# A change to a kernel

A Trainium2 kernel in raw Bass. Each change is traced through the code before it is run; then its result is given, and at the end why.

## The inputs

From the reference program:

~~~python
D_MODEL = 1024
BATCH = 1
SEQ = 512
DEPTH = 4
DEC_BATCH = 8
DEC_SEQ = 1
PAST_LEN = 512
PAGE_SIZE = 128
N_MIXERS = 3
N_RET_LAYERS = (DEPTH + 2) // 3
N_POOL_LAYERS = (DEPTH + 1) // 3
N_DSA_LAYERS = DEPTH // 3
RET_HEADS = 4
RET_KEY_DIM = D_MODEL // RET_HEADS
RET_VAL_DIM = 2 * RET_KEY_DIM
RET_CHUNK = 128
RET_IN = 2 * RET_HEADS * RET_KEY_DIM + 2 * RET_HEADS * RET_VAL_DIM
POOL_WINDOWS = (2, 4, 8, 16)
POOL_GROUP_DIM = D_MODEL // len(POOL_WINDOWS)
POOL_HIST = max(POOL_WINDOWS) - 1
ATTN_HEADS = 8
ATTN_HEAD_DIM = D_MODEL // ATTN_HEADS
IDX_HEADS = 4
IDX_DIM = 64
IDX_SCALE = (IDX_HEADS ** -0.5) * (IDX_DIM ** -0.5)
TOPK_MAX = 256
DSA_Q_BLOCK = 16
DSA_IN = 3 * D_MODEL + IDX_HEADS * IDX_DIM + IDX_DIM + IDX_HEADS
FFN_DIM = -(-8 * D_MODEL // (3 * 256)) * 256
ROPE_THETA = 10000.0
LN_EPS = 1e-5
DEEPNORM_ALPHA = (2.0 * DEPTH) ** 0.25
DEEPNORM_BETA = (8.0 * DEPTH) ** -0.25
kernel_name = "hybrid_retention_pool_dsa_decoder_step"
def setup_inputs(seed: int = 0) -> dict:
    key = jax.random.key(seed)
    ks = jax.random.split(key, 24)
    n_pages = PAST_LEN // PAGE_SIZE
    n_used = DEC_BATCH * n_pages
    n_phys = n_used + (n_used + 3) // 4
    def nrm(k, shape, scale):
        return jax.random.normal(k, shape, F32) * scale
    hv = RET_HEADS * RET_VAL_DIM
    return {
        "x_prompt": nrm(ks[0], (BATCH, SEQ, D_MODEL), 1.0),
        "x_sample": nrm(ks[1], (DEC_BATCH, DEC_SEQ, D_MODEL), 1.0),
        "state_ret": nrm(ks[2], (N_RET_LAYERS, DEC_BATCH, RET_HEADS, RET_KEY_DIM, RET_VAL_DIM), 0.5),
        "state_pool": nrm(ks[3], (N_POOL_LAYERS, DEC_BATCH, POOL_HIST, D_MODEL), 1.0),
        "cache_k": nrm(ks[4], (N_DSA_LAYERS, n_phys, PAGE_SIZE, ATTN_HEADS, ATTN_HEAD_DIM), 1.0),
        "cache_v": nrm(ks[5], (N_DSA_LAYERS, n_phys, PAGE_SIZE, ATTN_HEADS, ATTN_HEAD_DIM), 1.0),
        "cache_kidx": nrm(ks[6], (N_DSA_LAYERS, n_phys, PAGE_SIZE, IDX_DIM), 1.0),
        "page_table": jax.random.permutation(ks[7], n_phys)[:n_used].reshape(DEC_BATCH, n_pages).astype(jnp.int32),
        "ret_w_in": nrm(ks[8], (N_RET_LAYERS, D_MODEL, RET_IN), D_MODEL ** -0.5),
        "ret_norm_g": 1.0 + nrm(ks[9], (N_RET_LAYERS, hv), 0.02),
        "ret_w_out": nrm(ks[10], (N_RET_LAYERS, hv, D_MODEL), hv ** -0.5 * DEEPNORM_BETA),
        "pool_w_grp": nrm(ks[11], (N_POOL_LAYERS, len(POOL_WINDOWS), POOL_GROUP_DIM, POOL_GROUP_DIM),
                          POOL_GROUP_DIM ** -0.5 * DEEPNORM_BETA),
        "pool_scale": 1.0 + nrm(ks[12], (N_POOL_LAYERS, D_MODEL), 0.02),
        "dsa_w_in": nrm(ks[13], (N_DSA_LAYERS, D_MODEL, DSA_IN), D_MODEL ** -0.5),
        "dsa_w_out": nrm(ks[14], (N_DSA_LAYERS, D_MODEL, D_MODEL), D_MODEL ** -0.5 * DEEPNORM_BETA),
        "ffn_w_in": nrm(ks[15], (DEPTH, D_MODEL, 2 * FFN_DIM), D_MODEL ** -0.5),
        "ffn_w_out": nrm(ks[16], (DEPTH, FFN_DIM, D_MODEL), FFN_DIM ** -0.5 * DEEPNORM_BETA),
        "ln_g": 1.0 + nrm(ks[17], (DEPTH, 2, D_MODEL), 0.02),
        "ln_b": nrm(ks[18], (DEPTH, 2, D_MODEL), 0.02),
    }
def setup_inputs(seed=0):
    import zlib
    import numpy as np
    out = dict(_drawn_inputs(seed))
    spreads = {}
    factors = {'ret_norm_g': 8.0, 'pool_scale': 8.0}
    for name, (base, spread) in spreads.items():
        noise = np.random.default_rng([zlib.crc32(name.encode()), seed]).standard_normal(out[name].shape)
        drawn = base * np.exp(spread * noise) if base else spread * noise
        out[name] = __import__('jax').numpy.asarray(drawn.astype(out[name].dtype))
    for name, factor in factors.items():
        out[name] = (out[name] * factor).astype(out[name].dtype)
    return out
~~~

## The kernel

This version passes the check below. Parts that the changes do not touch are left out, as marked.

~~~python
from contextlib import ExitStack
import numpy as np
import concourse.bass as bass
from concourse import mybir
P = 128
D = 1024
DC = D // P
SEQ = 512
NB = 8
T = SEQ + NB
HALF = T // 2
QT = SEQ // P
# ... lines 13 to 15 left out
RH, RK, RV = 4, 256, 512
KC, VC = RK // P, RV // P
WINDOWS = (2, 4, 8, 16)
HIST = 15
# ... lines 20 to 30 left out
ASCALE = float(AD) ** -0.5
# ... lines 32 to 40 left out
for _l, _kind in enumerate(("ret", "pool", "dsa", "ret")):
# ... lines 42 to 47 left out
    STAGES += [(f"norm{_l}a", 1, 0), (f"up{_l}a", FA // 2, 4), (f"down{_l}a", 1, 8),
               (f"up{_l}b", FB // 2, 4), (f"down{_l}b", 1, 8), (f"norm{_l}b", 1, 0)]
STAGES += [("end", 1, 0)]
RET = dict(
    raw_qk=4, raw_v=4, sil_g=4, qk_hi=2, kn_hi=4, v_hi=5, att_hi=4, st_sc=8, sf_cp=2, gate_hi=5,
    rope=8, qs=4, qk_lo=2, kn_lo=4, v_lo=5, att_m=4, att_lo=4, sg_n=4, s_new=16, o_bn=5, o_ag=5, o_n=5,
    gate_m=5, gate_lo=5, z_add=8, sn_cp=1,
    rs_e=5, rs_p=5, kt=2, vt=5, att=4, o_mm=4, vb=8, so_mm=4, sf_mm=2, ot=5,
    head_in=48, sf_out=16, st_in0=32, st_in1=32, st_in2=32, st_in3=32,
# ... lines 57 to 62 stand in the diff
                  w_hi=0, w_lo=0, mm=0, w_in0=0, w_in1=0, w_in2=0, w_in3=0),
    "ret": RET,
# ... lines 65 to 72 stand in the diff
    "q": dict(pick=96, bias=4, d_raw=8, rot=8, d_rope=24, q_hi=8, q_lo=8, qs_cp=8,
              qi_t=2, qi_c=2, qm=13, prodi=1, ki_w=1, wcol=1, kx_t=8, kx_c=8, kx_mm=8, rel=2,
              lw=1, sc_mm=1, sc_cp=2, base=4),
    "kv": dict(d_raw=4, rot=2, d_rope=6, qa_h=2, qa_l=2, k_hi=2, k_lo=2, ks_cp=4, kk_tp=2, vv_tp=2, kn_cp=4, vn_cp=4,
               vv_hi=2, vv_lo=2, kv_out=128, s_mm=8, s_sc=8, nmx=8, p_exp=8, p_rc=8, p_n=8, p_tp=8, p_hi=8, p_lo=8,
               pv=2, o_hi=2, o_lo=2),
    "past": dict(sp_pick=48, row=10, row_t=1, row_c=1, b64_mm=1, b64=2, qc=8, kmm=8, kr_v=8, pz=1, s64=1, pr=1,
                 sm=2, smx=2, sm_e=1, sm_n=2, pt_t=1, dg=1, pc=1, ov=1, om=1, oh=1, osum=2, o_hi=1, o_lo=1,
                 **{f"kp_in{b}": 32 for b in range(8)}),
# ... lines 82 to 93 stand in the diff
        return name[:-1] + "_" + name[-1]
    return name
RET_UNITS = []
# ... lines 97 to 103 left out
class Marks:
    def __init__(self, nc, ctx):
        names = sorted({n for per in PER.values() for n in per} - set(SHARED))
        self.sem = {n: ctx.enter_context(nc.semaphore(n)) for n in names}
        self.sem.update({n: self.sem[by] for n, by in SHARED.items()})
        self.first, self.unit0, self.where = {}, {}, {}
        count, unit = dict.fromkeys(names, 0), 0
        for stage, passes, units in STAGES:
# ... lines 112 to 120 left out
    def here(self, stage, i=0):
        per, first = self.per(stage), self.first[stage]
        def at(name, k):
            name = SHARED.get(name, name)
            return self.sem[name], i * per.get(name, 0) + (first[name] + k)
# ... lines 126 to 132 left out
    def next_unit(self, stage, i, k, ahead):
# ... lines 134 to 142 left out
        while k >= units and kind_of(stage) != "ret":
# ... lines 144 to 154 left out
def passes(eng, n, first=0):
    if first:
        yield 0
    if n > 1:
# ... lines 159 to 165 stand in the diff
    return "sums" + stage[3:]
LAG = 3
EARLY = 4
# ... lines 169 to 180 left out
def trunk(nc, A, O):
    with ExitStack() as ctx:
        marks = Marks(nc, ctx)
        S = marks.sem
        V, C, G, M = nc.vector, nc.scalar, nc.gpsimd, nc.tensor
# ... lines 186 to 188 left out
        x_h = sb("x_h", [P, DC, T], F32R)
        x_l = sb("x_l", [P, DC, T], F32R)
# ... lines 191 to 193 left out
        rr = sb("rr", [P, 13984], F32R)
        wf = sb("wf", [P, 11924])
        rtab = sb("rtab", [P, 2, T])
        ident = sb("ident", [P, P])
# ... lines 198 to 204 left out
        ps = ctx.enter_context(nc.psum_tensor("ps", [P, 8, 512], F32))
# ... lines 206 to 210 left out
        sq, ln_e = view(wf, 2080, 2, T), view(wf, 2080, DC, T)
# ... lines 212 to 221 left out
        def normed(t):
# ... lines 223 to 231 left out
        ve, rs, mhalf = tiny[:, 40:45], tiny[:, 45:50], tiny[:, 50:51]
        lve, lrs = tiny[:, 51:56], tiny[:, 56:61]
        hist, inv, tail = wf[:, 6240:7264], wf[:, 7264:7328], wf[:, 7328:8352]
# ... lines 235 to 240 stand in the diff
        pe_ = view(wf, 3624, 2, SEQ)
        dtab, itab = view(wf, 6240, 2, T), view(wf, 7280, 2, T)
        bias, sc = wf[:, 8320:9600], wf[:, 9600:10752]
# ... lines 244 to 246 left out
        qi_h, qi_l = view(rr, 8320, 2, T), view(rr, 9360, 2, T)
        ki_h, ki_l = rr[:, 10400:10920], rr[:, 10920:11440]
        q_h, q_l = view(rr, 0, AH, T), view(rr, AH * T, AH, T)
        qa_h, qa_l, ka_h, ka_l = (rr[:, 8320 + n * T:8840 + n * T] for n in range(4))
        va_h, va_l = view(rr, 10400, QT, P), view(rr, 10912, QT, P)
        p_h, p_l = view(rr, 11424, 2, SEQ), view(rr, 12448, 2, SEQ)
# ... lines 253 to 260 left out
        scs, rel = wf[0:NB, 7280:7793], wf[0:32, 7796:8309]
# ... lines 262 to 264 left out
        lw, fold, expand = dsx[0:32, 608:616], dsx[0:32, 616:624], dsx[0:NB, 624:688]
        wcol = dsx[0:32, 688:689]
        base_i, base_f, base = (dsx[0:NB, 692 + 4 * n:696 + 4 * n] for n in range(3))
        idx_u, row, part = (wf[0:NB, 4660 + P * n:4660 + P * (n + 1)] for n in range(3))
# ... lines 269 to 280 left out
        def weights(stage, i, k):
            layer = int("".join(ch for ch in stage if ch.isdigit()))
            kind = kind_of(stage)
            if kind == "ret":
                if k < 12:
                    w = A["ret_w_in"][layer // 3].rearrange("(c p) n -> p c n", p=P)
                    part, c = [(0, k), (1, k - 2), (2, k - 4), (3, k - 8)][(k >= 2) + (k >= 4) + (k >= 8)]
# ... lines 288 to 336 left out
        def split_hi(act, stage, i, k):
            n, m = slot_of(stage, i, k), columns(stage, i, k)
            if kind_of(stage) == "ret":
                turn = (marks.unit(stage, i, k) // 4 + 1) * 16
            else:
                turn = (i * (marks.where[stage][1] // 4) + ((marks.unit0[stage] + k) // 4 + 1)) * 16
# ... lines 343 to 356 left out
        def multiply(pe, stage, i, k, rhs_h, rhs_l, cs, part=None):
            n = slot_of(stage, i, k)
            part = part or range(cs)
# ... lines 360 to 462 left out
        def _(pool):
# ... lines 464 to 538 left out
            def pool_out(stage):
                at = marks.here(stage)
                pool.wait_ge(*at("tail_cp", 2))
                pool.dma_start(O[4][0, 0], tail[0:HIST, :]).then_inc(S["pl_out"], 16)
                pool.dma_start(O[5][0, :, HIST - 1], tail[HIST:HIST + NB, :]).then_inc(S["pl_out"], 16)
                pool.dma_start(O[5][0, :, 0:HIST - 1], A["state_pool"][0][:, 1:HIST]).then_inc(S["pl_out"], 16)
# ... lines 545 to 578 left out
            def index_pages(stage):
                at = marks.here(stage)
                pool.wait_ge(S["pages_in"], 16)
                pool.wait_ge(*at("x_lo", 0))
# ... lines 583 to 595 left out
                    gather(at, "cache_v", b, 1)
            def table_back(stage):
                pool.wait_ge(*marks.here("past" + stage[4:])("ov", 1))
# ... lines 599 to 605 stand in the diff
                        load_tables("idx2")
                elif kind_of(stage) == "pool":
                    pool_out(stage)
                elif kind_of(stage) == "idx":
                    index_pages(stage)
                    kidx_out(stage)
                elif kind_of(stage) == "kv":
                    kv_out(stage, n)
                elif kind_of(stage) == "past":
                    past(stage)
                elif kind_of(stage) == "proj":
                    table_back(stage)
                elif kind_of(stage) == "ret":
                    last = "start" if stage == "ret0" else f"norm{int(stage[3:]) - 1}b"
                    pool.wait_ge(*marks.here(last)("x_lo", DC))
                    ret(stage)
        @block.scalar
        def _(act):
            def x_hi(at, c, ready):
                act.wait_ge(*at(ready, (c + 1) * (2 if ready == "x_t" else 1)))
                C.activation(x_h[:, c, :], x[:, c, :], ACT.Copy).then_inc(S["x_hi"], 1)
            def start(stage):
                at = marks.here(stage)
                act.wait_ge(*at("x_in", 48))
                C.activation(ident_r[:], ident[:], ACT.Copy).then_inc(S["idr"], 1)
# ... lines 631 to 634 left out
            def ret(stage):
                at0 = marks.here(stage)
                act.wait_ge(*at0("x_lo", 0))
                act.wait_ge(*at0("x_hi", 0))
                C.activation(x[:], x[:], ACT.Copy, scale=ALPHA).then_inc(S["xs"], 1)
                def before_gates(i):
# ... lines 641 to 646 left out
                    def raw_qk(n):
                        if i:
                            act.wait_ge(*marks.here(stage, i - 1)("ot", n + 1))
                        C.activation(halves(raw[:, n]), acc[slot_of(stage, i, n) % 2], ACT.Copy,
                                     scale=1.0 if n < 2 else RK ** -0.5).then_inc(S["raw_qk"], 1)
# ... lines 652 to 659 left out
                    def kn_hi(t):
                        act.wait_ge(*at("kt", t // 2 + 1))
                        C.activation(kn_h[:, t], ps[:, 4 + t // 2, (t % 2) * RK:(t % 2 + 1) * RK], ACT.Copy,
                                     scale=hc(i, t, t + 1)).then_inc(S["kn_hi"], 1)
# ... lines 664 to 670 left out
                    def att_hi(t):
# ... lines 672 to 678 left out
                    def gate_hi(i, t):
# ... lines 680 to 687 left out
                    def tail(n):
# ... lines 689 to 744 left out
                    if i == RH - 1:
# ... lines 746 to 749 left out
                        gate_hi(i, 4)
                def project(i):
                    last = i == RH - 1
                    for k in range(12, 20):
                        if k == 19 and last:
# ... lines 755 to 758 left out
                        if 12 < k < 19 and last:
# ... lines 760 to 763 left out
            def square(at, at_z, m):
                act.wait_ge(*at_z("z_add", m + 1))
                if m >= 2:
                    act.wait_ge(*at("sum_q", m - 1))
# ... lines 768 to 783 stand in the diff
                    for m in range(2):
                        if g:
                            act.wait_ge(*at("z_add", 2 * g - 1 + m))
                        C.activation(halves(ysc[:, m]), acc[m], ACT.Copy, scale=headc[:, 2 * g + m:2 * g + m + 1]
                                     ).then_inc(S["y_sc"], 1)
# ... lines 789 to 794 left out
            def index(stage):
                at = marks.here(stage)
                for k in range(4):
# ... lines 798 to 801 left out
                    if k < 3:
                        act.wait_ge(*at("d_rope", 3 * k + 3))
                        C.activation(qi_h[:, k, :] if k < 2 else ki_h, d_f[:, k % 2], ACT.Copy).then_inc(S["d_hi"], 1)
                act.wait_ge(*at("wi_tp", 1))
                C.activation(wi, view(ps[:, 6], 0, QT, P)[:, :, P - IH:P], ACT.Copy, scale=ISCALE).then_inc(S["ki_cp"], 1)
                C.activation(wi_s[0:NB, :], ps[0:NB, 7, P - IH:P], ACT.Copy, scale=ISCALE).then_inc(S["ki_cp"], 1)
# ... lines 808 to 815 left out
            def queries(stage):
                at = marks.here(stage)
                def point(n):
# ... lines 819 to 824 left out
                    elif n == 3:
                        act.wait_ge(*at("ki_w", 1))
                        C.activation(wcol, ps[0:32, 6, 301:302], ACT.Copy, scale=float(D)).then_inc(S["wcol"], 1)
                        C.activation(rel[:, PAST:PAST + 1], ps[0:32, 6, 300:301], ACT.Relu, scale=float(D)
                                     ).then_inc(S["rel"], 1)
                    elif 4 <= n < 4 + NB:
                        b = n - 4
                        act.wait_ge(*at("kx_t", b + 1))
                        C.activation(kiT[0:ID, b % 2], ps[0:ID, 7, :], ACT.Copy).then_inc(S["kx_c"], 1)
                    elif n == 13:
                        act.wait_ge(*at("kx_mm", NB))
                        C.activation(rel[:, 0:PAST], ps[0:32, 6, :], ACT.Relu).then_inc(S["rel"], 1)
# ... lines 837 to 891 left out
            def past(stage):
# ... lines 893 to 897 left out
                C.activation(sm, sm, ACT.Exp, bias=smc[:, 1:2], scale=ASCALE, accum_out=smc[:, 2:3]).then_inc(S["sm_e"], 1)
# ... lines 899 to 926 left out
            def last_norm(stage, which):
# ... lines 928 to 932 left out
                for c in range(DC):
                    act.wait_ge(*at("ln_e", c + 1))
                    col = which * DC + c
                    C.activation(x[:, c, :], ln_e[:, c], ACT.Identity, scale=lncol[:, 0, col:col + 1],
                                 bias=lncol[:, 1, col:col + 1]).then_inc(S["x_n"], 1)
# ... lines 938 to 942 left out
            def norm(stage, which):
# ... lines 944 to 946 left out
                for c in range(DC):
                    act.wait_ge(*at("ln_e", c + 1))
                    col = which * DC + c
# ... lines 950 to 956 stand in the diff
                        affine(x).then_inc(S["x_n"], 1)
                        x_hi(at, c, "x_n")
            for stage, n, units in STAGES:
                kind = kind_of(stage)
# ... lines 961 to 973 left out
                elif kind == "past":
                    past(stage)
                elif kind in ("up_a", "up_b"):
# ... lines 977 to 990 stand in the diff
                                ).then_inc(S["x_lo"], 1)
            def start(stage):
                at = marks.here(stage)
                for name, head_start in HEAD_START.items():
                    dve.sem_inc(S[name], head_start)
                for c in range(DC):
# ... lines 997 to 999 left out
                    if c:
                        x_lo(at, c - 1)
                x_lo(at, DC - 1)
                for k in range(2):
                    split_lo(dve, *marks.next_unit(next(s for s, _, u in STAGES if u), 0, 0, k))
            def add_up(at, m):
# ... lines 1006 to 1011 left out
                V.tensor_tensor(sum_s, sum_s, x[:, m, :], ALU.add).then_inc(S["sum_s"], 1)
                dve.wait_ge(*at("sq", m + 1))
                dve.wait_ge(*at("sum_q", m))
                V.tensor_tensor(sum_q, sum_q, sq[:, m % 2], ALU.add).then_inc(S["sum_q"], 1)
            def ret(stage):
# ... lines 1017 to 1019 left out
                def before_gates(i):
                    at = marks.here(stage, i)
                    def rope(n):
# ... lines 1023 to 1028 left out
                        V.tensor_tensor(f, two, cos, ALU.mult).then_inc(S["rope"], 1)
                        dve.wait_ge(*at("rope", 4 * n + 1))
                        V.tensor_tensor(two, two, sin, ALU.mult).then_inc(S["rope"], 1)
                        dve.wait_ge(*at("rope", 4 * n + 2))
                        V.tensor_tensor(f[:, 0], f[:, 0], two[:, 1], ALU.subtract).then_inc(S["rope"], 1)
                        V.tensor_tensor(f[:, 1], f[:, 1], two[:, 0], ALU.add).then_inc(S["rope"], 1)
                    def qk_lo(n):
                        dve.wait_ge(*at("qk_hi", n + 1))
                        V.tensor_tensor(qk_l[:, 2 * n:2 * n + 2], (q_f, k_f)[n],
                                        qk_h[:, 2 * n:2 * n + 2].bitcast(F32), ALU.subtract).then_inc(S["qk_lo"], 1)
# ... lines 1039 to 1059 left out
                    def att_lo(t):
# ... lines 1061 to 1093 left out
                    def gate_lo(i, t):
# ... lines 1095 to 1107 left out
                    def tail(n):
# ... lines 1109 to 1138 left out
                            V.tensor_copy(own, new_q[:, :, j]).then_inc(S["qs"], 1)
# ... lines 1140 to 1207 left out
                def project(i):
                    last = i == RH - 1
                    for k in range(12, 20):
                        dve.wait_ge(*unit_mark("mm", stage, i, k))
                        V.tensor_tensor(halves(x[:, k - 12]), acc[slot_of(stage, i, k) % 2], halves(x[:, k - 12]), ALU.add
                                        ).then_inc(S["z_add"], 1)
                        if not (last and k == 19):
                            split_next(split_lo, dve, stage, i, k)
                        if last:
                            dve.wait_ge(*marks.here(stage, i)("z_add", k - 11))
# ... lines 1218 to 1221 left out
            def pooling(stage):
                at = marks.here(stage)
                done = [0]
                def win_op(wait, issue):
                    if wait:
                        dve.wait_ge(*at("win", wait))
                    issue().then_inc(S["win"], 1)
                    done[0] += 1
                def residual(g):
                    if g == 0:
                        dve.wait_ge(*at("pl_tail", 2))
                    split_next(split_lo, dve, stage, 0, g)
                    for m in range(2):
                        dve.wait_ge(*at("y_sc", 2 * g + m + 1))
                        V.scalar_tensor_tensor(x[:, 2 * g + m], x[:, 2 * g + m], ALPHA, ysc[:, m], ALU.mult, ALU.add
                                               ).then_inc(S["z_add"], 1)
                        dve.wait_ge(*at("z_add", 2 * g + m + 1))
                        add_up(at, 2 * g + m)
                dve.wait_ge(*at("pl_in", 48))
                dve.wait_ge(*at("x_n", 0))
# ... lines 1242 to 1261 stand in the diff
                        win_op(0, lambda: V.tensor_reduce(dd[:, c, SEQ:T], past[:, c, :, HIST - w + 1:HIST], AX.X, ALU.add))
                    n = done[0]
                    win_op(n, lambda: V.tensor_tensor(dd[:, :, 0:16], dd[:, :, 0:16], xs[:, :, 0:16], ALU.subtract))
                    win_op(0, lambda: V.tensor_tensor(dd[:, :, SEQ:T], dd[:, :, SEQ:T], xd, ALU.add))
                    n = done[0]
# ... lines 1267 to 1272 stand in the diff
                    if g:
                        residual(g - 1)
                residual(3)
            def d_rotate(at, k, tab, slot, to, bank=4):
                dve.wait_ge(*at("rot", k + 1))
                dve.wait_ge(*at("d_rope", 3 * k))
                V.tensor_tensor(halves(d_t), ps[:, bank:bank + 2, 0:HALF], halves(tab[:, 1]), ALU.mult).then_inc(S["d_rope"], 1)
                V.tensor_tensor(d_f[:, to], d_raw[:, slot], tab[:, 0], ALU.mult).then_inc(S["d_rope"], 1)
                dve.wait_ge(*at("d_rope", 3 * k + 2))
                V.tensor_tensor(d_f[:, to], d_f[:, to], d_t, ALU.add).then_inc(S["d_rope"], 1)
            def index(stage):
                at = marks.here(stage)
                dve.wait_ge(*at("tab_in", 80))
                for k in range(4):
                    split_next(split_lo, dve, stage, 0, k)
                    if k < 3:
# ... lines 1289 to 1292 left out
                        dve.wait_ge(*at("d_hi", k + 1))
                        hi, lo = (qi_h[:, k, :], qi_l[:, k, :]) if k < 2 else (ki_h, ki_l)
                        V.tensor_tensor(lo, d_f[:, k % 2], hi.bitcast(F32), ALU.subtract).then_inc(S["d_lo"], 1)
                dve.wait_ge(*at("ki_cp", 4))
                for n in range(12):
                    t, h = n // 4 + 1, n % 4
                    w, to, ev = (t + 1) * P, SC_AT[t], (t - 1) * 5 + h
# ... lines 1300 to 1303 left out
                    else:
                        dve.wait_ge(*at("sc", ev))
                        V.scalar_tensor_tensor(sc[:, to:to + w], rl[:, n % 2, 0:w], wi[:, t, h:h + 1], sc[:, to:to + w],
                                               ALU.mult, ALU.add).then_inc(S["sc"], 1)
# ... lines 1308 to 1344 left out
                        V.tensor_scalar(lw, fold, wcol, None, ALU.mult).then_inc(S["lw"], 1)
# ... lines 1346 to 1362 left out
            def attend(stage, n):
# ... lines 1364 to 1406 left out
                for g in range(2 * n):
# ... lines 1408 to 1423 left out
                    for t in range(QT):
                        w, m, to = (t + 1) * P, 4 * q + t, BIAS_AT[t]
# ... lines 1426 to 1429 left out
                        V.tensor_tensor_reduce(out=pe_[:, t % 2, 0:w], in0=ps[:, 4 + t, 0:w], in1=bias[:, to:to + w],
                                               scale=ASCALE, scalar=-3.0e38, op0=ALU.add, op1=ALU.max,
# ... lines 1432 to 1453 left out
            def past(stage):
# ... lines 1455 to 1498 left out
                V.tensor_tensor(o_l[:, :, SEQ:T], osum.rearrange("p b h -> p h b"), o_h[:, :, SEQ:T].bitcast(F32),
                                ALU.subtract).then_inc(S["o_lo"], 1)
# ... lines 1501 to 1505 left out
            def up(stage, n):
                for i in passes(dve, n):
                    at = marks.here(stage, i)
                    for q in range(2):
# ... lines 1510 to 1513 left out
                        V.tensor_tensor(halves(h_raw[:, q]), acc[1], halves(sil[:, q]), ALU.mult).then_inc(S["h_raw"], 1)
# ... lines 1515 to 1517 left out
                        V.tensor_tensor(h_l[:, at_m, :], h_raw[:, q:q + 1], h_h[:, at_m, :].bitcast(F32),
                                        ALU.subtract).then_inc(S["h_lo"], 1)
            def down(stage, kind):
                at = marks.here(stage)
                for k in range(8):
                    dve.wait_ge(*unit_mark("mm", stage, 0, k))
                    if kind == "down_b":
                        V.tensor_tensor(halves(x[:, k]), acc[k % 2], halves(x[:, k]), ALU.add).then_inc(S["z_add"], 1)
                    else:
                        V.scalar_tensor_tensor(halves(x[:, k]), halves(x[:, k]), ALPHA, acc[k % 2], ALU.mult, ALU.add
                                               ).then_inc(S["z_add"], 1)
                    if kind == "down_a" or k < 7:
                        split_next(split_lo, dve, stage, 0, k)
                    if kind != "down_a":
                        dve.wait_ge(*at("z_add", k + 1))
                        add_up(at, k)
            def norm(stage):
# ... lines 1535 to 1546 left out
                V.tensor_tensor(lve, lve, lve, ALU.mult).then_inc(S["ln_v"], 1)
                dve.wait_ge(*at("stat", 3))
                dve.wait_ge(*at("ln_v", 2))
                V.tensor_tensor(lve, square, lve, ALU.subtract).then_inc(S["ln_v"], 1)
                dve.wait_ge(*at("ln_v", 3))
                V.tensor_scalar(lve, lve, 0.0, EPS, ALU.max, ALU.add).then_inc(S["ln_v"], 1)
                dve.wait_ge(*at("ln_sd", 1))
                V.reciprocal(lrs, lve).then_inc(S["ln_rs"], 1)
                if last_unit(stage):
                    split_next(split_lo, dve, *last_unit(stage))
# ... lines 1557 to 1562 stand in the diff
                    end = marks.here("end")
                    for name in ("st_out0", "st_out1", "st_out2", "st_out3", "sf_out", "pl_out"):
                        dve.wait_ge(*end(name, 0))
                    for c in range(DC):
                        dve.wait_ge(*at("ln_d", c + 1))
                        V.tensor_tensor(halves(ln_e[:, c]), halves(ln_e[:, c]), ps[:, 6:8, 0:HALF], ALU.mult
                                        ).then_inc(S["ln_e"], 1)
# ... lines 1570 to 1577 left out
                    return
                for c in range(DC):
                    dve.wait_ge(*at("ln_d", c + 1))
                    V.tensor_tensor(halves(ln_e[:, c]), halves(ln_e[:, c]), ps[:, 6:8, 0:HALF], ALU.mult
# ... lines 1582 to 1590 stand in the diff
                    start(stage)
                elif kind == "ret":
                    ret(stage)
                elif kind == "pool":
# ... lines 1595 to 1600 left out
                    attend(stage, n)
                elif kind == "past":
                    past(stage)
                elif kind in ("up_a", "up_b"):
# ... lines 1605 to 1611 stand in the diff
            def turn(out, src, n):
                return M.transpose(out, src, ident[0:n, 0:n])
            def start(stage):
                at = marks.here(stage)
                pe.wait_ge(*at("x_in", 48))
                for c in range(DC):
                    if c >= 2:
                        pe.wait_ge(*at("x_t", 2 * c - 2))
                    for t in range(QT):
                        mm = turn(ps[:, 4 + c % 2, t * P:(t + 1) * P], xin[:, t, c * P:(c + 1) * P], P)
                    mm.then_inc(S["x_tp"], 1)
                    turn(ps[:, 6 + c % 2, 0:NB], xin_s[0:NB, c * P:(c + 1) * P], NB).then_inc(S["xs_tp"], 1)
            def ret(stage):
# ... lines 1625 to 1632 left out
                def unit(i, k):
# ... lines 1634 to 1636 left out
                    else:
                        pe.wait_ge(*marks.here(stage)("z_add", place - 1))
# ... lines 1639 to 1642 left out
                def project(i):
                    at = marks.here(stage, i)
                    for b, t in ((0, 3), (1, 5)):
                        pe.wait_ge(*at("gate_lo", t))
# ... lines 1647 to 1651 left out
                for i in range(RH):
# ... lines 1653 to 1729 left out
                    def tail(n):
# ... lines 1731 to 1803 left out
                        read_states(i, 3)
                        turn_outputs(i, 4, ("s_new", 2 * NB))
                        project(i)
# ... lines 1807 to 1822 stand in the diff
                    pe.wait_ge(*(at("y_sc", 2 * g) if g else at("z_add", 0)))
                    slot = slot_of(stage, 0, g) % 2
                    wh, wl = (w[:, slot, 0:512].rearrange("p (c n) -> p c n", c=2) for w in (w_h, w_l))
                    for m in range(2):
                        for b, cols in enumerate(prompt_halves()):
                            for c in range(2):
                                to = slice(m * P, (m + 1) * P)
                                mm = three(ps[:, 2 * m + b, 0:HALF], wh[:, c, to], wl[:, c, to],
                                           d_h[:, 2 * g + c, cols], d_l[:, 2 * g + c, cols], c == 0, c == 1)
                    mm.then_inc(S["mm"], 1)
            def rotate(at, k, m, slot, bank=4):
                for b, cols in enumerate(prompt_halves()):
                    mm = M.matmul(ps[:, bank + b, 0:HALF], m, d_raw[:, slot, cols], start=True, stop=True)
                mm.then_inc(S["rot"], 1)
            def index(stage):
                at = marks.here(stage)
                pe.wait_ge(*at("z_add", 0))
# ... lines 1840 to 1856 left out
                turn(ps[0:NB, 7, 384:448], d_f[0:ID, 0, SEQ:T], ID).then_inc(S["wi_tp"], 1)
                pe.wait_ge(*at("d_lo", 3))
# ... lines 1859 to 2042 left out
            def norm(stage, before):
                at = marks.here(stage)
                held = stage not in ("norm0b", "norm3b")
                pe.wait_ge(*at("z_add", -1))
# ... lines 2047 to 2052 left out
                for n, (total, name) in enumerate(((sum_s, "sum_s"), (sum_q, "sum_q"))):
                    pe.wait_ge(*at(name, 0))
                    for t in range(QT + 1):
                        first = t * P if t < QT else T - P
# ... lines 2057 to 2062 left out
                for b, cols in enumerate(prompt_halves()):
                    for t in range(QT + 1):
                        a, e = max(t * P, cols.start), min(t * P + P, cols.stop)
                        if a < e:
                            first = t * P if t < QT else T - P
# ... lines 2068 to 2073 left out
            for stage, n, units in STAGES:
# ... lines 2075 to 2090 left out
                    project(stage)
                elif kind in ("up_a", "up_b"):
                    up(stage, n)
                elif kind == "down_a":
# ... lines 2095 to 2101 stand in the diff
                    def sample(b):
                        pe.wait_ge(*at("ln_d", 0))
                        for c in range(4 * b, 4 * b + 4):
                            mm = turn(ps[0:NB, 4 + b, (c % 4) * P:(c % 4 + 1) * P], x[:, c, SEQ:T], P)
                        mm.then_inc(S["ys_tp"], 1)
                    pe.wait_ge(*at("z_add", 0))
                    for c in range(DC):
                        pe.wait_ge(*at("x_n", c + 1 - DC))
                        if c >= 4:
                            pe.wait_ge(*(at("y_cv", (c - 3) // 2) if c % 2 else at("y_cp", (c - 2) // 2)))
                        for t in range(QT):
                            mm = turn(ps[:, c % 4, t * P:(t + 1) * P], x[:, c, t * P:(t + 1) * P], P)
# ... lines 2114 to 2117 left out
def constants():
    f = np.float32
    pos = np.concatenate([np.arange(SEQ), np.full(NB, PAST)]).astype(f)
    def table(half, rows):
        inv = np.power(f(10000.0), -np.arange(half, dtype=f) / f(half)).astype(f)
# ... lines 2123 to 2138 left out
    inv = np.concatenate([1.0 / np.minimum(w, np.arange(16) + 1) for w in WINDOWS]).astype(f)
# ... lines 2140 to 2162 left out
~~~

## The check

Each version is built for the chip and then run in the instruction-level simulator with its race detector on. The run must end, and the outputs must be finite and agree with the reference within bounds. A version can fail by a data race, a semaphore race, a deadlock, NaN or inf, wrong values, a read of memory that it has not written, or a refusal by the build. The simulator fills memory that was never written with NaN and refuses most reads of bytes that still belong to an earlier tile. The race detector takes semaphore waits and drains, with what follows from them, as order. Queue order serves between TensorE's matmuls and transposes, except in the row-tile case below; on another engine it does not order a compute instruction's write after an earlier compute instruction's read, whatever the distance. It also counts as data races, when nothing orders them, two engines on one PSUM bank and 32-partition quadrant, reads included; two matmuls from different row tiles of one tiling mode into one bank and quadrant; and two Pool instructions in which different Q7 cores both read or both write the same 16 partitions, the cores being counted from each operand's start partition. A wait on an engine's compute instruction covers its earlier compute instructions. Most reads of SBUF or PSUM bytes last written under another tensor's name are refused, padding included.

## Change 1, to the kernel above

~~~diff
--- before.py
+++ after.py
@@ -57,6 +57,8 @@
     st_out0=32, st_out1=32, st_out2=32, st_out3=32, xs=0)
 NORM = dict(stat=3, ln_v=4, ln_sd=1, ln_rs=1, ln_b=1, ln_d=8, ln_e=8, x_n=8, x_hi=8, x_lo=8)
 STAT_AT = 300
+WIDE = WINDOWS[-1]
+NORM_POOL = dict(NORM, x_hi=2, x_lo=2)
 HEAD_START = dict(z_add=8, h_lo=2, sil=1, h_raw=1, d_rope=3, o_lo=1, p_lo=1, pv=1, vv_tp=1)
 PER = {
     "start": dict(x_tp=8, xs_tp=8, x_t=16, x_hi=8, x_lo=8, x_in=48, const=16 * 3, pages_in=16, tiny_c=2, carried=0, idr=1, **HEAD_START,
@@ -65,8 +67,8 @@
     "up_a": dict(sil=2, h_raw=2, h_hi=2, h_lo=2), "up_b": dict(sil=2, h_raw=2, h_hi=2, h_lo=2),
     "down_a": dict(z_add=8), "down_b": dict(z_add=8, sq=8, sum_s=8, sum_q=8),
     "sums": dict(sq=8, sum_s=8, sum_q=8),
-    "norm": NORM,
-    "pool": dict(pl_in=16 * 3, pl_tail=2, pl_hist=2, pl_out=16 * 3, tail_cp=2, win=48, d_hi=4, d_lo=4, y_sc=8,
+    "norm": NORM, "norm_pool": NORM_POOL,
+    "pool": dict(pl_in=16 * 3, pl_tail=2, pl_hist=2, pl_out=16 * 3, tail_cp=2, w_id=2, w_mm=1, w_cp=1, win=41, d_hi=4, d_lo=4, y_sc=8,
                  z_add=8, sq=8, sum_s=8, sum_q=8),
     "idx": dict(tab_in=16 * 5, kv_out=32, d_raw=4, rot=3, d_rope=9, d_hi=3, d_lo=3, wi_tp=1,
                 ki_cp=4, s_idx=12, rl=12, sc=15, sv_i=3, kx_in=16 * 32, pt_in=16 * 3, pk_in=16),
@@ -82,12 +84,14 @@
     "proj": dict(z_add=8, sq=8, sum_s=8, sum_q=8, rtab_in=16),
     "end": dict(y_tp=8, ys_tp=2, y_cp=5, y_cv=5, y_out=64),
 }
-SHARED = dict(ki_w="qs", wcol="att", kx_t="att_m", kx_c="att_hi", kx_mm="att_lo", rel="gate_hi", lw="gate_lo",
+SHARED = dict(w_id="p_exp", w_mm="s_mm", w_cp="vv_hi", ki_w="qs", wcol="att", kx_t="att_m", kx_c="att_hi", kx_mm="att_lo", rel="gate_hi", lw="gate_lo",
               sc_mm="gate_m", sc_cp="kn_hi", b64_mm="sf_cp", b64="kt", qi_t="o_ag", qi_c="o_bn", qm="o_mm",
               prodi="o_n", pt_t="ot", om="qk_hi", oh="kn_lo", dg="qk_lo", ov="rope", osum="s_new", sm_e="sg_n", sm_n="sil_g",
               smx="raw_qk", sm="so_mm", pr="st_sc", s64="v_hi")
 def kind_of(stage):
     name = "".join(ch for ch in stage if not ch.isdigit())
+    if stage == "norm0b":
+        return "norm_pool"
     if name.startswith("norm"):
         return "norm"
     if name[:-1] in ("up", "down"):
@@ -159,7 +163,7 @@
         with eng.Fori(first, n - 1) as i:
             yield i
     yield n - 1
-POOL_OPS = [9, 20, 33, 48]
+POOL_OPS = [9, 20, 33, 41]
 SC_AT = [0, 0, 2 * P, 5 * P]
 BIAS_AT = [0, P, 3 * P, 6 * P]
 def sums(stage):
@@ -235,6 +239,7 @@
         win = [view(wf, 8352, 2, SEQ), view(wf, 9376, 2, SEQ)]
         dd, ysc = view(wf, 10400, 2, T), view(wf, 4160, 2, T)
         d_h, d_l = view(rr, 0, DC, T), view(rr, DC * T, DC, T)
+        w_now, w_was = (rr[:, 2 * DC * T + n * P:2 * DC * T + (n + 1) * P] for n in range(2))
         d_raw, d_f, d_t = view(wf, 0, 2, T), view(wf, 1040, 2, T), wf[:, 2080:2600]
         rl = view(wf, 2600, 2, SEQ)
         kn, vn = view(wf, 2600, QT, P), view(wf, 3112, QT, P)
@@ -599,7 +604,7 @@
                 pool.dma_start(rtab[:], A["ret_tab"].rearrange("a p t -> p a t")).then_inc(S["rtab_in"], 16)
             there = [s for s, _, _ in STAGES]
             for stage, n, units in STAGES:
-                if kind_of(stage) == "norm":
+                if kind_of(stage) in ("norm", "norm_pool"):
                     if stage == "norm0a" and "pool1" in there:
                         load_pool("pool1")
                     elif stage == "norm1a" and "idx2" in there:
@@ -768,16 +773,24 @@
                 C.activation(sq[:, m % 2], x[:, m, :], ACT.Square).then_inc(S["sq"], 1)
             def pooling(stage):
                 at = marks.here(stage)
+                C.activation(w_now, ident[:], ACT.Copy, scale=1.0 / WIDE - 1.0).then_inc(S["w_id"], 1)
+                C.activation(w_was, ident[:], ACT.Copy, scale=1.0 / WIDE).then_inc(S["w_id"], 1)
                 act.wait_ge(*at("pl_in", 48))
                 for b in range(2):
                     act.wait_ge(*at("pl_tail", b + 1))
-                    C.activation(tail[0:HIST + NB, b * SEQ:(b + 1) * SEQ], ps[0:HIST + NB, 4 + b, :], ACT.Copy
+                    C.activation(tail[0:HIST + NB, b * SEQ:(b + 1) * SEQ], ps[0:HIST + NB, b, :], ACT.Copy
                                  ).then_inc(S["tail_cp"], 1)
+                def wide_copy():
+                    act.wait_ge(*at("w_mm", 1))
+                    act.wait_ge(*at("d_lo", 3))
+                    C.activation(dd[:, :, 16:SEQ], ps[:, 4:6, 16:SEQ], ACT.Copy).then_inc(S["w_cp"], 1)
                 def d_hi(g):
                     act.wait_ge(*at("win", POOL_OPS[g]))
                     C.activation(d_h[:, 2 * g:2 * g + 2], dd, ACT.Copy).then_inc(S["d_hi"], 1)
                 d_hi(0)
                 for g in range(4):
+                    if g == 2:
+                        wide_copy()
                     if g < 3:
                         d_hi(g + 1)
                     act.wait_ge(*unit_mark("mm", stage, 0, g))
@@ -950,7 +963,9 @@
                     def affine(to):
                         return C.activation(to[:, c, :], ln_e[:, c], ACT.Identity, scale=lncol[:, 0, col:col + 1],
                                             bias=lncol[:, 1, col:col + 1])
-                    if c == 0:
+                    if stage == "norm0b" and c < DC - 2:
+                        affine(x).then_inc(S["x_n"], 1)
+                    elif c == 0:
                         affine(x_h).then_inc(S["x_hi"], 1)
                         affine(x).then_inc(S["x_n"], 1)
                     else:
@@ -977,14 +992,14 @@
                     up(stage, n)
                 elif kind in ("down_a", "down_b", "proj"):
                     down(stage, kind != "down_a")
-                elif kind == "norm":
+                elif kind in ("norm", "norm_pool"):
                     (last_norm if stage == f"norm{DEPTH - 1}b" else norm)(stage, 2 * layer + (stage[-1] == "b"))
                 elif kind == "end":
                     pass
         @block.vector
         def _(dve):
-            def x_lo(at, c, normed=False):
-                dve.wait_ge(*at("x_hi", c + 1))
+            def x_lo(at, c, normed=False, skipped=0):
+                dve.wait_ge(*at("x_hi", c + 1 - skipped))
                 if normed:
                     dve.wait_ge(*at("x_n", c + 1))
                 V.tensor_tensor(x_l[:, c, :], x[:, c, :], x_h[:, c, :].bitcast(F32), ALU.subtract
@@ -1242,20 +1257,31 @@
                 for g, w in enumerate(WINDOWS):
                     xs = x[:, 2 * g:2 * g + 2, 0:SEQ]
                     xd = x[:, 2 * g:2 * g + 2, SEQ:T]
-                    last = xs
-                    for l in range(g + 1):
-                        to, sh, n = win[l % 2], 2 ** l, done[0]
-                        win_op(n, lambda: V.tensor_tensor(to[:, :, sh:SEQ], last[:, :, sh:SEQ], last[:, :, 0:SEQ - sh],
-                                                          ALU.add))
-                        win_op(0, lambda: V.tensor_copy(to[:, :, 0:sh], last[:, :, 0:sh]))
-                        last = to
-                    n = done[0]
-                    if g:
+                    table = inv[:, 16 * g:16 * g + 16].rearrange("p (o t) -> p o t", o=1).to_broadcast([P, 2, 16])
+                    if w == WIDE:
                         dve.wait_ge(*at("d_lo", g))
-                    table = inv[:, 16 * g:16 * g + 16].rearrange("p (o t) -> p o t", o=1).to_broadcast([P, 2, 16])
-                    win_op(n, lambda: V.scalar_tensor_tensor(dd[:, :, 16:SEQ], last[:, :, 16:SEQ], 1.0 / w,
-                                                             xs[:, :, 16:SEQ], ALU.mult, ALU.subtract))
-                    win_op(0, lambda: V.tensor_tensor(dd[:, :, 0:16], last[:, :, 0:16], table, ALU.mult))
+                        dve.wait_ge(*at("w_mm", 1))
+                        win_op(0, lambda: V.tensor_tensor(dd[:, :, 0:16], ps[:, 4:6, 0:16], xs[:, :, 0:16], ALU.add))
+                        n = done[0]
+                        win_op(n, lambda: V.scalar_tensor_tensor(dd[:, :, 1:16:2], xs[:, :, 0:1].to_broadcast([P, 2, 8]),
+                                                                 1.0 / WIDE, dd[:, :, 1:16:2], ALU.mult, ALU.add))
+                        n = done[0]
+                        win_op(n, lambda: V.scalar_tensor_tensor(dd[:, :, 0:16], dd[:, :, 0:16], float(WIDE), table,
+                                                                 ALU.mult, ALU.mult))
+                    else:
+                        last = xs
+                        for l in range(g + 1):
+                            to, sh, n = win[l % 2], 2 ** l, done[0]
+                            win_op(n, lambda: V.tensor_tensor(to[:, :, sh:SEQ], last[:, :, sh:SEQ], last[:, :, 0:SEQ - sh],
+                                                              ALU.add))
+                            win_op(0, lambda: V.tensor_copy(to[:, :, 0:sh], last[:, :, 0:sh]))
+                            last = to
+                        n = done[0]
+                        if g:
+                            dve.wait_ge(*at("d_lo", g))
+                        win_op(n, lambda: V.scalar_tensor_tensor(dd[:, :, 16:SEQ], last[:, :, 16:SEQ], 1.0 / w,
+                                                                 xs[:, :, 16:SEQ], ALU.mult, ALU.subtract))
+                        win_op(0, lambda: V.tensor_tensor(dd[:, :, 0:16], last[:, :, 0:16], table, ALU.mult))
                     dve.wait_ge(*at("pl_hist", 2))
                     past = ps[:, 6 + g // 2, (g % 2) * 240:(g % 2) * 240 + 240].rearrange("p (c b t) -> p c b t", c=2, b=NB)
                     for c in range(2):
@@ -1267,6 +1293,8 @@
                     win_op(n, lambda: V.scalar_tensor_tensor(dd[:, :, SEQ:T], dd[:, :, SEQ:T], 1.0 / w, xd, ALU.mult,
                                                              ALU.subtract))
                     assert done[0] == POOL_OPS[g], done
+                    if w == WIDE:
+                        dve.wait_ge(*at("w_cp", 1))
                     dve.wait_ge(*at("d_hi", g + 1))
                     V.tensor_tensor(d_l[:, 2 * g:2 * g + 2], dd, d_h[:, 2 * g:2 * g + 2].bitcast(F32), ALU.subtract
                                     ).then_inc(S["d_lo"], 1)
@@ -1557,6 +1585,7 @@
                 def copy_rows(c):
                     dve.wait_ge(*end("y_tp", c + 1))
                     V.tensor_copy(yout[:, :, c * P:(c + 1) * P], view(ps[:, c % 4], 0, QT, P)).then_inc(S["y_cv"], 1)
+                skipped = DC - 2 if stage == "norm0b" else 0
                 less_mean(EARLY)
                 dve.wait_ge(*at("ln_b", 1))
                 if stage == f"norm{DEPTH - 1}b":
@@ -1582,9 +1611,10 @@
                                     ).then_inc(S["ln_e"], 1)
                     if c + EARLY + 1 < DC:
                         less_mean(c + EARLY + 1)
-                    if c:
+                    if c and not skipped:
                         x_lo(at, c - 1, True)
-                x_lo(at, DC - 1, True)
+                for c in (range(skipped, DC) if skipped else (DC - 1,)):
+                    x_lo(at, c, True, skipped)
             for stage, n, units in STAGES:
                 kind = kind_of(stage)
                 if kind == "start":
@@ -1605,7 +1635,7 @@
                     up(stage, n)
                 elif kind in ("down_a", "down_b", "proj"):
                     down(stage, kind)
-                elif kind == "norm":
+                elif kind in ("norm", "norm_pool"):
                     norm(stage)
         @block.tensor
         def _(pe):
@@ -1807,16 +1837,35 @@
             def pooling(stage):
                 at = marks.here(stage)
                 pe.wait_ge(*at("x_n", 0))
+                pe.wait_ge(*at("z_add", 0))
                 for c in range(DC):
-                    mm = turn(ps[0:HIST + NB, 4 + c // 4, (c % 4) * P:(c % 4 + 1) * P], x[:, c, SEQ - HIST:T], P)
+                    mm = turn(ps[0:HIST + NB, c // 4, (c % 4) * P:(c % 4 + 1) * P], x[:, c, SEQ - HIST:T], P)
                     if c % 4 == 3:
                         mm.then_inc(S["pl_tail"], 1)
                 pe.wait_ge(*at("pl_in", 48))
+                pe.wait_ge(*at("ln_e", 0))
                 n = NB * HIST
                 for c in range(DC):
                     mm = turn(ps[:, 6 + c // 4, (c % 4) * n:(c % 4 + 1) * n], hist[0:n, c * P:(c + 1) * P], n)
                     if c % 4 == 3:
                         mm.then_inc(S["pl_hist"], 1)
+                def wide_window(m):
+                    pe.wait_ge(*at("w_id", 2))
+                    pe.wait_ge(*at("x_lo", 0))
+                    c = DC - 2 + m
+                    for j in range(WIDE):
+                        first = j + j % 2
+                        for part in (x_h, x_l):
+                            mm = M.matmul(ps[:, 4 + m, first:SEQ], w_was if j else w_now, part[:, c, first - j:SEQ - j],
+                                          start=(j == 0 and part is x_h), stop=(j == WIDE - 1 and part is x_l))
+                    if m:
+                        mm.then_inc(S["w_mm"], 1)
+                wide_window(0)
+                for g in range(4):
+                    if g == 1:
+                        wide_window(1)
+                    elif g == 0:
+                        pe.wait_ge(*at("tail_cp", 2))
                 for g in range(4):
                     pe.wait_ge(*unit_mark("w_lo", stage, 0, g))
                     pe.wait_ge(*at("d_lo", g + 1))
@@ -2095,7 +2144,7 @@
                     down(stage, FA)
                 elif kind == "down_b":
                     down(stage, FB)
-                elif kind == "norm":
+                elif kind in ("norm", "norm_pool"):
                     norm(stage, None)
                 elif kind == "end":
                     at = marks.here(stage)
~~~

### Trace

1. The hunks in order.
- Constants: adds `WIDE = 16` and `NORM_POOL` with `x_hi=2, x_lo=2`.
- `PER`: `norm_pool`, and in `pool` `w_id=2, w_mm=1, w_cp=1, win=41`.
- `SHARED`: `w_id` on `p_exp`, `w_mm` on `s_mm`, `w_cp` on `vv_hi`. `kind_of("norm0b")` becomes `norm_pool`.
- `POOL_OPS[3]` becomes 41.
- `w_now, w_was` are views of rr at 8320:8448 and 8448:8576.
- Pool engine: the kind test takes both norms.
- ACT pooling: two scaled identities, tail copies from banks 0 and 1, and `wide_copy` from banks 4:6 into `dd[:, :, 16:SEQ]`.
- ACT norm: norm0b makes `x_h` for c=6,7 only. The dispatch is widened.
- DVE: `x_lo` takes `skipped`. Window 16 reads `ps[:, 4:6, 0:16]` in place of the ladder. A `w_cp` wait precedes `d_l`. norm0b splits only c=6,7.
- PE: tail transposes go to banks 0 and 1, with new waits on `z_add` and `ln_e`. `wide_window` fills banks 4 and 5. The dispatch is widened.

2. norm0b counts. ACT at c=0..5 does `affine(x)` only. c=6,7 take the else arm, and each increments `x_hi`, total 2. DVE calls `x_lo(at, 6, True, 6)` and `x_lo(at, 7, True, 6)`, waiting `x_hi` 1 and 2 and `x_n` 7 and 8. Total `x_lo` is 2. Both match `NORM_POOL`. Chunks 0..5 of `x_h` stay old, and the only printed pool-stage reader is `wide_window` with c = `DC - 2 + m`, which is 6 or 7.

3. The w_now bytes. Does anything still read rr 8320:8576 when ACT writes it with no wait? ACT has passed `ln_e` of norm0b. DVE made that after `z_add`, and `z_add` followed `mm` of down0b, so the FFN reads of rr are behind it. PE waits `w_id` 2 before reading. The end column 8576 is below 13984.

4. Window arithmetic. j=0 uses `w_now` = 1/16 − 1 over 0:512 with `start` on `x_h`, so the whole bank is set. j=1: first=2, source 1:511. j=2: first=2, source 0:510. j=15: first=16, source 1:497. For t ≥ 16 all sixteen terms arrive, minus x[t]. For odd t below 16 the term j=t, which is x[0]/16, is missing. DVE adds xs back over 0:16, then adds x[0]/16 at `1:16:2`, eight columns, then multiplies by 16 and the table. The later subtract of xs completes it. Values agree, and both factors are exact.

5. Window op counts. g=0: 2 ladder, 2 scale, 2 reduce, 3 closing, which is 9. Groups 1 and 2 reach 20 and 33. g=3 now has 3 + 2 + 3 = 8, giving 41. The assert holds.

6. PSUM banks 0 and 1. PE waits `z_add` 0 before the tail transposes, so down0b's drains are done. ACT reads banks 0 and 1 and increments `tail_cp`. PE waits `tail_cp` 2 in the added loop before the first group multiply writes banks 0..3. Banks 6 and 7: `ln_e` 0 covers DVE's last norm read there. Banks 4 and 5: `x_lo` 0 covers DVE's part of the norm, and the statistics reads fed it.

7. Banks 4 and 5 after `w_mm`. Two engines read them:
ACT: `act.wait_ge(*at("w_mm", 1))`, `act.wait_ge(*at("d_lo", 3))`, then `C.activation(dd[:, :, 16:SEQ], ps[:, 4:6, 16:SEQ], ACT.Copy)`.
DVE: `d_lo` 3 and `w_mm` 1, then `V.tensor_tensor(dd[:, :, 0:16], ps[:, 4:6, 0:16], ...)`.
The columns are disjoint, but banks and quadrants are identical. The Trainium skill's PSUM page says ScalarE and VectorE reads of one bank and quadrant collide even at disjoint columns, and the check counts it. Does some other chain order the pair?

8. Is DVE held behind the copy? After `d_lo` 3 DVE runs `residual(1)`, which waits `y_sc` 3 and 4 and, through `add_up`, `sq` 3 and 4. A wait on an ACT mark issued after `wide_copy` would order the reads. `y_sc` 3 and 4 belong to ACT's g=1 trip, before it. The square calls are in left-out lines, but their place is forced. In the passing code ACT's g=2 trip opens with `d_hi(3)`, waiting on the last group-3 window op, and DVE issues those ops only after `residual(1)`. If `sq` 3 or 4 came after `d_hi(3)`, that code would deadlock. So they fall in the g=1 trip, ahead of `wide_copy`. DVE's waits therefore say nothing about the copy. Its `w_cp` wait stands after all eight ops.

9. Is ACT held behind DVE's read? The read increments `win` to 34. Before the copy ACT has waited `win` 33 at most, `d_lo` 3, `w_mm`, and `z_add` up to 4 in its squares. All precede the read. So neither direction is ordered. In time they also meet: once `sq` 4 is done ACT goes straight to a 992-element copy, while DVE does one `sum_q` add of 520 columns and then reads bank 4.

10. A second place on ACT: `wide_copy` writes `dd[:, :, 16:SEQ]`, and `d_hi(3)` reads all of `dd` after waiting only `win` 41. The `win` chain never passes through `w_cp`, so ACT reads back its own write with no completion wait. The skill's VectorE page measures a same-engine read-after-write as stale without a semaphore, and reports the same for a ScalarE accumulator output used as the next `scale`. This is a further unordered pair, met later.

11. Deadlock check. `wide_copy` needs `d_lo` 3, which needs `d_hi(2)`, issued in ACT's g=1 trip. PE issues `wide_window` before the group loop with only `w_id`, `x_lo` and earlier waits. `w_cp` then frees DVE. There is no cycle. The shared semaphores are used by kv only much later, with offsets taken from `first`. Whether left-out lines test `kind_of(...) == "norm"` cannot be seen.

12. Weighing: arithmetic, counts and progress hold. The bank 4 and 5 reads by ACT and DVE have no order either way on any schedule and are met first, with the `dd` read-back behind them. The forecast is a data race, reported as a PSUM bank conflict between `wide_copy` and the first window-16 op.

Verdict before the run: it fails with a data race (chance of passing: 4 in 100).

### Result

The version failed with a data race.

~~~text
PsumBankConflict: PSUM bank conflict (core 0): DVE READ(ps) and the earlier Activation READ(ps) both use PSUM bank 4, partitions 0-31, and nothing orders them: the earlier instruction is Activation instruction #426 and engine DVE is only synchronized with Activation instructions through #425.
Prior Instruction I-3196 : ACT Activation wait:S[d_lo]>=3 out=[dt.float32@wf_set+10416:[[11924, 128], [520, 2], [1, 496]]] in=[dt.float32@ps_set+2064:[[4096, 128], [512, 2], [1, 496]], 0, 1, 0] func=ActivationFunctionType.Copy  update:S[vv_hi]++1
Current Instruction I-6839 : DVE TensorTensor wait:S[s_mm]>=1 out=[dt.float32@wf_set+10400:[[11924, 128], [520, 2], [1, 16]]] in=[dt.float32@ps_set+2048:[[4096, 128], [512, 2], [1, 16]], dt.float32@x_set+3120:[[4160, 128], [520, 2], [1, 16]]] op=AluOpType.add  update:S[win]++1
~~~

## Trying a fix

Steps 7 to 9 found it: I-3196 is `wide_copy`, I-6839 the first window-16 op, both reading bank 4. Step 10's read-back is unordered too. Moving DVE's `w_cp` wait ahead of that op orders the bank reads and carries the copy into `win` 41, which `d_hi(3)` awaits.

~~~diff
--- before.py
+++ after.py
@@ -1262,4 +1262,5 @@
                         dve.wait_ge(*at("d_lo", g))
                         dve.wait_ge(*at("w_mm", 1))
+                        dve.wait_ge(*at("w_cp", 1))
                         win_op(0, lambda: V.tensor_tensor(dd[:, :, 0:16], ps[:, 4:6, 0:16], xs[:, :, 0:16], ALU.add))
                         n = done[0]
@@ -1294,6 +1295,4 @@
                                                              ALU.subtract))
                     assert done[0] == POOL_OPS[g], done
-                    if w == WIDE:
-                        dve.wait_ge(*at("w_cp", 1))
                     dve.wait_ge(*at("d_hi", g + 1))
                     V.tensor_tensor(d_l[:, 2 * g:2 * g + 2], dd, d_h[:, 2 * g:2 * g + 2].bitcast(F32), ALU.subtract
~~~

DVE now touches banks 4 and 5 only after the copy has completed, and its later `win` marks and `d_l` read follow `w_cp`. No count changes. The new risk is a deadlock: the copy must need nothing that DVE issues after this wait. Its printed waits, `w_mm` and `d_lo` 3, need nothing later, and ACT's g=1 squares likely rest on `residual(1)`, already issued. A second fault in left-out lines, such as another test of the norm kind, remains possible. Chance of passing: 85 in 100.

The patched version passed the check.

The run confirms that the moved `w_cp` wait brings the version through the check, without deadlock; it was not run on a chip. The patch cures the fault. It gives up the overlap of ACT's copy with DVE's window-16 ops. ACT could instead wait for `win` 34 before the copy, and for `w_cp` 1 before `d_hi(3)`. The kept `w_mm` wait is now redundant. The remark on the squares rests on left-out lines, as its "likely" says.

## Why change 1 failed

The deciding rule is the checker's: two engines on one PSUM bank and quadrant need an order, reads included. The Trainium skill's PSUM page states the same for ScalarE with VectorE. Before the change DVE read neither bank 4 nor bank 5 in `pooling`: its ladder took its input from `x`, and only ACT's tail copies read those banks there.

A chip would be harmed if the reads overlap: the page measured `PSUM_COLLISION`, status 1004 and mostly wrong data for such reads. This kernel on a chip: not run.

The trace in hindsight. The forecast was right, and by the real cause. Steps 7 to 9 decided it, and they hold. Step 8 inferred the place of the left-out square calls from a deadlock argument; the message neither names those calls nor contradicts it. Recounted: 3 + 2 + 3 = 8 ops, 33 + 8 = 41, and 2 × 496 = 992 copied elements.

Step 10's second fault, `d_hi(3)` reading ACT's own copy without `w_cp` in its chain, was never reported, since the run stopped at the first one. The patched version orders it too, because `win` 41 now follows `w_cp` 1; no run tested that pair alone. The pass of the patched version also settles in the simulator the doubts over window values, counts, deadlock and unseen `kind_of` tests.

To carry over. When two engines access one PSUM bank and 32-partition quadrant, check for a semaphore chain between the two accesses themselves, in either direction, even if both only read. A shared wait on the producer does not order them, and accesses to disjoint columns can still collide. Different banks or quadrants do not need that chain.
